# A change to a kernel

A Trainium2 kernel in Tile. Each change is traced through the code before it is run; then its result is given, and at the end why.

## The inputs

From the reference program:

~~~python
D_MODEL = 1024
BATCH = 1
SEQ = 1024
DEPTH = 2
CHUNK = 64
Q_BLOCK = 128
ROPE_THETA = 500000.0
NORM_EPS = 1e-6
N_MIXERS = 2
DA_HEADS = 8
DA_HEAD_DIM = D_MODEL // (2 * DA_HEADS)
DA_ROT = DA_HEAD_DIM // 4
MLA_HEADS = 16
MLA_Q_RANK = 384
MLA_KV_RANK = 256
MLA_NOPE = 64
MLA_ROPE = 32
MLA_V = 64
FFN_HIDDEN = 2816
CONV_WIDTH = 3
N_DA_LAYERS = (DEPTH + N_MIXERS - 1) // N_MIXERS
N_MLA_LAYERS = DEPTH // N_MIXERS
kernel_name = "hybrid_diffattn_mla_convffn"
_drawn_inputs = setup_inputs
def setup_inputs(seed: int = 0) -> dict:
    key = jax.random.key(seed)
    ks = jax.random.split(key, 24)
    f32 = jnp.float32
    def nrm(k, shape, scale):
        return jax.random.normal(k, shape, f32) * scale
    def gain(k, shape):
        return 1.0 + 0.01 * jax.random.normal(k, shape, f32)
    mla_in = MLA_Q_RANK + MLA_KV_RANK + MLA_ROPE
    return {
        "x": jax.random.normal(ks[0], (BATCH, SEQ, D_MODEL), f32),
        "attn_norm_g": gain(ks[1], (DEPTH, D_MODEL)),
        "ffn_norm_g": gain(ks[2], (DEPTH, D_MODEL)),
        "da_w_qkv": nrm(ks[3], (N_DA_LAYERS, D_MODEL, 3 * D_MODEL), D_MODEL ** -0.5),
        "da_lam_q1": nrm(ks[4], (N_DA_LAYERS, DA_HEAD_DIM), 0.1),
        "da_lam_k1": nrm(ks[5], (N_DA_LAYERS, DA_HEAD_DIM), 0.1),
        "da_lam_q2": nrm(ks[6], (N_DA_LAYERS, DA_HEAD_DIM), 0.1),
        "da_lam_k2": nrm(ks[7], (N_DA_LAYERS, DA_HEAD_DIM), 0.1),
        "da_subln_g": gain(ks[8], (N_DA_LAYERS, 2 * DA_HEAD_DIM)),
        "da_w_o": nrm(ks[9], (N_DA_LAYERS, D_MODEL, D_MODEL), D_MODEL ** -0.5),
        "mla_w_in": nrm(ks[10], (N_MLA_LAYERS, D_MODEL, mla_in), D_MODEL ** -0.5),
        "mla_q_norm_g": gain(ks[11], (N_MLA_LAYERS, MLA_Q_RANK)),
        "mla_kv_norm_g": gain(ks[12], (N_MLA_LAYERS, MLA_KV_RANK)),
        "mla_w_uq": nrm(ks[13], (N_MLA_LAYERS, MLA_Q_RANK, MLA_HEADS * (MLA_NOPE + MLA_ROPE)), MLA_Q_RANK ** -0.5),
        "mla_w_ukv": nrm(ks[14], (N_MLA_LAYERS, MLA_KV_RANK, MLA_HEADS * (MLA_NOPE + MLA_V)), MLA_KV_RANK ** -0.5),
        "mla_w_o": nrm(ks[15], (N_MLA_LAYERS, MLA_HEADS * MLA_V, D_MODEL), (MLA_HEADS * MLA_V) ** -0.5),
        "ffn_w_up": nrm(ks[16], (DEPTH, D_MODEL, 2 * FFN_HIDDEN), D_MODEL ** -0.5),
        "ffn_conv_w": nrm(ks[17], (DEPTH, CONV_WIDTH, 2 * FFN_HIDDEN), CONV_WIDTH ** -0.5),
        "ffn_conv_b": nrm(ks[18], (DEPTH, 2 * FFN_HIDDEN), 0.01),
        "ffn_w_down": nrm(ks[19], (DEPTH, FFN_HIDDEN, D_MODEL), FFN_HIDDEN ** -0.5),
        "final_norm_g": gain(ks[20], (D_MODEL,)),
    }
def setup_inputs(seed=0):
    import zlib
    import numpy as np
    out = dict(_drawn_inputs(seed))
    spreads = {}
    factors = {'attn_norm_g': 3.952,
     'ffn_norm_g': 6.366,
     'da_subln_g': 7.177,
     'mla_q_norm_g': 8.0,
     'mla_kv_norm_g': 21.677,
     'ffn_conv_b': 6.612,
     'final_norm_g': 34.883}
    for name, (base, spread) in spreads.items():
        noise = np.random.default_rng([zlib.crc32(name.encode()), seed]).standard_normal(out[name].shape)
        drawn = base * np.exp(spread * noise) if base else spread * noise
        out[name] = __import__('jax').numpy.asarray(drawn.astype(out[name].dtype))
    for name, factor in factors.items():
        out[name] = (out[name] * factor).astype(out[name].dtype)
    return out
~~~

## The kernel

This version passes the check below. Parts that the changes do not touch are left out, as marked.

~~~python
from contextlib import ExitStack
from types import SimpleNamespace
import numpy as np
import concourse.bass as bass
import concourse.tile as tile
from concourse import mybir
from concourse.masks import make_identity
F32 = mybir.dt.float32
F32R = mybir.dt.float32r
AF = mybir.ActivationFunctionType
ALU = mybir.AluOpType
AX = mybir.AxisListType
PSUM = bass.MemoryType.PSUM
DRAM = bass.MemoryType.DRAM
P = 128
S = 1024
D = 1024
NT = S // P
KD = D // P
# ... lines 20 to 30 left out
NF = FFN // P
def blocks(n, step=512):
    return [(a, min(step, n - a)) for a in range(0, n, step)]
class Ring:
    def __init__(self, k, *places):
        self.k, self.places, self.n = k, places, 0
    def __call__(self, shape, dt=F32):
        place = self.places[self.n % len(self.places)]
        self.n += 1
        return self.k.at(place, shape, dt)
class Trunk:
    def __init__(self, tc, ctx, a):
# ... lines 43 to 46 left out
        self.mem = pool("mem")
        self.ps = pool("ps", space=PSUM)
        self.dr = pool("dr", space=DRAM)
        self.n = 0
        for kind, count, size in (("s", 14, 2048), ("u", 16, 1024), ("h", 14, 512)):
            for i in range(count):
                self.at(f"{kind}{i}", [P, size])
    def name(self, s):
        self.n += 1
        return f"{s}_{self.n}"
    def t(self, pool, tag, shape, bufs, dt=F32):
        return pool.tile(shape, dt, tag=tag, bufs=bufs, name=self.name(tag))
# ... lines 59 to 64 stand in the diff
            piece = piece.bitcast(dt)
        if len(shape) == 3:
            piece = piece.rearrange("p (a b) -> p a b", b=shape[2])
        return piece
    def ring(self, *places):
        return Ring(self, *places)
# ... lines 71 to 76 stand in the diff
        return self.t(self.ps, "S", [P, 1024], 2)
    def bank(self, tag="b"):
        return self.t(self.ps, tag, [P, 512], 1 if tag == "u" else 3)
    def mm3(self, out, lh, ll, rh, rl, first, last, onto=False):
        mm = self.nc.tensor.matmul
        mm(out, lh, rl, start=first, stop=False, skip_group_check=onto)
        mm(out, lh, rh, start=False, stop=False, skip_group_check=onto)
        mm(out, ll, rh, start=False, stop=last, skip_group_check=onto)
    def hi(self, out, src, eng=None):
        if eng is self.nc.vector:
            eng.tensor_copy(out, src)
        else:
            self.nc.scalar.copy(out, src)
    def lo(self, out, src, hi, eng=None):
        (eng or self.nc.vector).tensor_sub(out, src, hi.bitcast(F32))
    def fetch(self, src, w):
        raw = self.raw([P, w])
        self.nc.sync.dma_start(raw, src)
        return raw
    def split(self, place, raw, eng=None):
        w = self.at(place, [P, 2, raw.shape[-1]], F32R)
        self.hi(w[:, 0, :], raw)
        self.lo(w[:, 1, :], raw, w[:, 0, :], eng or self.nc.gpsimd)
        return w[:, 0, :], w[:, 1, :]
    def scale(self, x, s, eng):
        if eng == "A":
# ... lines 103 to 105 left out
    def rstd(self, x, junk, n):
        return self.root(self.squares(x, junk), n)
    def squares(self, x, junk):
        s = self.stat()
        self.nc.scalar.activation(junk, x, AF.Square, accum_out=s)
        return s
    def root(self, s, n):
        nc, r = self.nc, self.stat()
        nc.vector.tensor_scalar(s, s, 1.0 / n, EPS, ALU.mult, ALU.add)
        nc.gpsimd.tensor_tensor(r, s, self.mhalf, ALU.pow)
        return r
# ... lines 117 to 125 left out
    def turn_blocks(self, src, dst):
        n = src.shape[-1] // P
        ps = self.bank()
        for k in range(n):
            self.nc.tensor.transpose(ps[:, k * P : (k + 1) * P], src[:, k * P : (k + 1) * P], self.ident)
        v = ps[:, : n * P].rearrange("p (k s) -> p k s", s=P)
        self.hi(dst(0), v)
        self.lo(dst(1), v, dst(0))
    def gain(self, place, src):
        g = self.at(place, [P, src.shape[-1]])
        self.nc.sync.dma_start(g, src.partition_broadcast(P))
        return g
# ... lines 138 to 140 left out
        self.ident = c("ident", [P, P])
# ... lines 142 to 168 left out
    def rope(self, ring, acc, cos, sin, half_rot, rows=P):
# ... lines 170 to 177 left out
    def turn(self, ring, p, probs):
        out = []
        for g in range(p + 1):
            ps = self.bank()
            which = [(0, 0), (0, 1), (1, 0), (1, 1)] if g < p else [(0, 0), (0, 1), (1, 1)]
            for j, (kb, t) in enumerate(which):
                k = (2 * g + kb) * P
                self.nc.tensor.transpose(ps[:, j * P : (j + 1) * P], probs[t][:, k : k + P], self.ident)
            m = len(which) * P
            x = ring([P, 2, 512], F32R)
            h, l = x[:, 0, :], x[:, 1, :]
            self.hi(h[:, :m], ps[:, :m])
            self.lo(l[:, :m], ps[:, :m], h[:, :m])
            out.append((h, l))
        return out
    @staticmethod
    def key_blocks(p, pt):
        for kb in range(2 * p + 2):
            last = kb == 2 * p + 1
# ... lines 197 to 199 left out
    def run(gen, n=None):
        while gen and (n is None or n > 0):
            try:
                next(gen[0])
            except StopIteration:
                gen.pop(0)
                continue
            if n is not None:
                n -= 1
# ... lines 209 to 234 left out
    def diff_attention(self, o_d, prefetch):
# ... lines 236 to 238 left out
        self.raw = self.ring(*self.cut("s13"))
# ... lines 240 to 255 left out
        def split_w(h, which):
            if h < DA_HEADS:
                raw = raws.pop((h, which))
# ... lines 259 to 299 left out
        def prepare(t):
            h, p = divmod(t, 4)
            if p == 0:
                split_w(h + 1, 1)
                fetch_w(h + 1, 0)
            if p == 1:
                split_w(h + 1, 0)
                fetch_w(h + 1, 2)
            if p == 2:
                split_w(h + 1, 2)
            if p == 3:
                fetch_w(h + 2, 1)
            if h + 1 == DA_HEADS:
                prefetch()
        def units(t):
            h, p = divmod(t, 4)
            todo = [[(h, 1, 1), (h, 2, 1)], [(h, 0, 1), (h + 1, 1, 0)], [(h + 1, 0, 0)], [(h + 1, 2, 0)]][p]
            return [unit(*u) for u in todo if u[0] < DA_HEADS]
        self.steps(lambda t: DaStep(self, R, *divmod(t, 4), heads, o_d), units, prepare, 4 * DA_HEADS)
    def da_unit(self, R, H, W, which, half, hd, tab):
# ... lines 320 to 336 left out
        lo, up = slice(0, 64), slice(64, 128)
# ... lines 338 to 343 left out
        else:
            qh, ql = hd["q"][half] = R.qh([P, 2, 512], F32R), R.ql[half]
            for c, own, other in ((0, lo, up), (1, up, lo)):
                self.hi(qh[own, c], r[own])
                self.hi(qh[other, c], r[own])
                self.lo(ql[c][own], r[own], qh[own, c], nc.gpsimd)
    PAIRS = [(q, q + 4) for q in range(4)]
    def project(self, i, ks, W, o_d, os, raw):
        nc = self.nc
        s = slice(i * P, (i + 1) * P)
        o = raw([P, 4, P])
        nc.sync.dma_start(o, o_d[ks[0] : ks[0] + 4, :, s].rearrange("k p s -> p k s"))
        oh, ol = (os([P, 4, P], F32R) for _ in range(2))
        self.hi(oh, o)
        self.lo(ol, o, oh, nc.gpsimd)
        def into(y, b):
            for j, k in enumerate(ks):
                self.mm3(y, oh[:, j, :], ol[:, j, :], W[k][0][:, b : b + 512], W[k][1][:, b : b + 512], j == 0, j == 3)
        return into
    def project_first(self, W, o_d, os, x_src, at, early):
        nc = self.nc
        X = [None] * NT
        for q, pair in enumerate(self.PAIRS):
            for i in pair:
                X[i] = at(q, i)
                nc.sync.dma_start(X[i], x_src[i * P : (i + 1) * P, :])
                into = self.project(i, range(0, 4), W, o_d, os, self.raw)
                if q < early:
                    for b in (0, 512):
                        y = self.bank("u")
                        into(y, b)
                        nc.vector.tensor_add(X[i][:, b : b + 512], X[i][:, b : b + 512], y)
                else:
                    y = self.big()
                    for b in (0, 512):
# ... lines 379 to 483 stand in the diff
        W, raws, made, srcs = {}, {}, {}, {}
        done = SimpleNamespace(hi=0, lo=0)
        def fetch(f):
            if f < NF:
                raws[f] = [self.fetch(a["ffn_up"][layer, half * NF + f], D) for half in range(2)]
        def sum_of(f, name):
            (gate, val) = raws[f]
            if (f, name) not in made:
                x, y, op = {
                    "S1": lambda: (val[:, first], val[:, rest], ALU.add),
                    "S2": lambda: (sum_of(f, "S1"), gate[:, first], ALU.subtract),
                    "S3": lambda: (gate[:, first], val[:, first], ALU.subtract),
                    "S4": lambda: (gate[:, rest], sum_of(f, "S2"), ALU.subtract),
                }[name]()
                made[f, name] = sums([P, 512])
                nc.vector.tensor_tensor(made[f, name], x, y, op)
            return made[f, name]
        def high(upto):
            while done.hi <= upto:
                n = done.hi
                done.hi += 1
                f = n // 7
                if f >= NF:
                    continue
                name = order(n)[0]
                gate, val = raws[f]
                src = {"A11": gate[:, first], "A12": gate[:, rest], "A22": val[:, rest]}.get(name)
                srcs[n] = sum_of(f, name) if src is None else src
                W[n] = ring([P, 2, 512], F32R)
                self.hi(W[n][:, 0, :], srcs[n])
        def low(upto, eng=None):
            while done.lo <= upto:
                n = done.lo
                done.lo += 1
                if n // 7 < NF:
                    self.lo(W[n][:, 1, :], srcs.pop(n), W[n][:, 0, :], eng)
        def prepare(upto):
            for n in range(done.hi, upto + 1):
                high(n)
                low(n, nc.gpsimd)
        def products(n, out, cols, onto=False):
            w, t = W[n], T[order(n)[1]]
            for k in range(4):
                wh, wl = (w[:, part, k * P : (k + 1) * P] for part in range(2))
                rh, rl = (t[part][:, k, cols] for part in range(2))
                self.mm3(out, wh, wl, rh, rl, k == 0 and not onto, k == 3, onto)
        def conv(f, u):
            t = [None, None]
            cv = [self.conv[layer][:, half * NF + f, :] for half in range(2)]
            def base(half):
                t[half] = self.at(pl.t[half], [P, S])
                nc.scalar.activation(t[half], u[half], AF.Identity, bias=cv[half][:, 3:4], scale=cv[half][:, 2:3])
            def tap(half, back):
                w = cv[half][:, 2 - back : 3 - back]
                nc.vector.scalar_tensor_tensor(t[half][:, back:], u[half][:, : S - back], w, t[half][:, back:], ALU.mult, ALU.add)
            def silu():
                nc.scalar.activation(t[0], t[0], AF.Silu)
            def gated():
                nc.vector.tensor_mul(u[0], t[0], t[1])
            def store():
# ... lines 544 to 551 stand in the diff
        outs = {}
        for j, cols in self.FIRST:
            name = order(j)[0]
            out = outs.get(j, bank.get(name))
            if out is None:
                out = outs[j] = self.bank("u")
            products(j, out[:, cols], cols)
            now, then = late.pop(0) if late else (lambda: None, lambda: None)
            if cols.stop == 512:
                if name == "A11":
                    u = gate, val = [self.at(place, [P, S]) for place in pl.u[:2]]
                    nc.scalar.copy(val[:, first], out)
                elif name == "S2":
                    add(gate[:, rest], out, val[:, first])
                elif name == "S3":
                    add(val[:, rest], out, gate[:, rest])
                    add(gate[:, rest], bank["S1"], gate[:, rest])
                elif name == "A12":
                    add(gate[:, first], out, val[:, first])
                elif name == "A22":
                    add(val[:, first], out, val[:, rest])
                    add(val[:, rest], bank["S1"], val[:, rest])
                if j == 6:
                    add(gate[:, rest], bank["S4"], gate[:, rest])
            now()
            then()
            if j == 6 and cols.stop == 512:
                region.__exit__(None, None, None)
            upto = ahead.pop(0)
            if upto == 7 and 1 not in raws:
                fetch(1)
            prepare(upto)
        region = self.tc.manual_schedule(engines={mybir.EngineType.PE, mybir.EngineType.DVE, mybir.EngineType.Activation})
        region.__enter__()
        before = conv(0, u)
        before.base(1)
        closing = None
        for f in range(1, NF):
            X = Y = Z = V = None
            u = gate, val = [self.at(place, [P, S]) for place in (pl.u[2:] if f % 2 else pl.u[:2])]
            for j in range(7):
                n = 7 * f + j
                if j == 0:
                    X = self.bank()
                elif j == 1:
                    Y = self.bank()
                elif j == 2:
                    two = self.big()
                    Z, V = two[:, first], two[:, rest]
# ... lines 601 to 643 left out
        pieces = [[closing, tap(1, 1)], [lambda: before.base(0), tap(1, 2)], [tap(0, 1)], [tap(0, 2), before.silu], [], [before.gated, before.store]]
        return pieces, region
    DOWN = {"M5": ("S1", "T1"), "M1": ("A11", "B11"), "M3": ("S4", "B22"), "M2": ("A12", "B21"), "M7": ("S3", "T3"),
            "M6": ("S2", "T2"), "M4": ("A22", "T4")}
    GROUPS = [(range(1, 6), ("M5", "M1", "M3", "M2", "M7", "M6", "M4")), (range(6, 11), ("M5", "M1", "M3", "M2", "M6", "M7", "M4"))]
    ONTO = {"M3": "M5", "M2": "M1", "M4": "M7"}
    SUMMED = {"M5": "C22", "M1": "U", "M3": "C12", "M2": "C11", "M7": "C22", "M6": "U", "M4": "C21"}
    SUMS = {
# ... lines 652 to 659 left out
    def down(self, layer, pl, g_d, x_d, done, ahead):
        nc, a = self.nc, self.a
        ring, temps = self.ring(*pl.down), self.ring(*[f"h{i}" for i in (9, 8, 3, 0, 5, 6, 7, 4, 1, 2)])
        first, rest = slice(0, 512), slice(512, 1024)
        todo = [(n, (m, *self.DOWN[m]), j) for n, (group, order) in enumerate(self.GROUPS) for m in order for j in group]
        places, blocks, made, ops = {}, {}, {}, {}
# ... lines 666 to 670 left out
        def fetch(j, name):
            unit, half = self.LIE[name if j < 6 else self.LIE2[name]]
            k = (j - 1) % 5, unit
            if k not in places:
                place = pl.units[unit][k[0]]
# ... lines 676 to 678 left out
        def value(j, name):
            if name not in self.SUMS:
                return blocks[j, name]
            if (j, name) not in made:
                x, y, op, place = self.SUMS[name]
# ... lines 684 to 687 left out
        def sums(i):
# ... lines 689 to 692 left out
        def high(i):
            if i < len(todo):
                n, (m, *names), j = todo[i]
                w = ops[m, j] = ring([P, 4, 512], F32R)
                for part, name in zip((0, 2), names):
                    self.hi(w[:, part, :], value(j, name))
        def low(i):
            if i >= len(todo):
                return
            n, (m, *names), j = todo[i]
            w = ops[m, j]
            for part, name in zip((0, 2), names):
                self.lo(w[:, part + 1, :], value(j, name), w[:, part, :])
            if n == 0:
                for name in self.NEXT.get(m, []):
                    fetch(j + 5, name)
            elif j == self.GROUPS[1][0][-1]:
                ahead(m, pl)
        at = SimpleNamespace(low=0)
# ... lines 712 to 718 left out
        X, raws, plain = [], [], []
# ... lines 720 to 775 left out
        before, region = yield
# ... lines 777 to 816 left out
        def evict(n, m, *qs):
            name = self.SUMMED[m]
            for q in qs or range(4):
                x, y = C[name][q], banks[m][q]
                if n == 0 and m == "M1":
                    nc.scalar.copy(x, y)
                else:
                    nc.vector.tensor_add(x, x, y)
# ... lines 825 to 832 left out
        for n, (group, names) in enumerate(self.GROUPS):
            last = n + 1 == len(self.GROUPS)
            for x, m in enumerate(names):
                if m in self.ONTO:
                    banks[m] = banks[self.ONTO[m]]
                elif (x + n) % 2 == 0:
                    two = [self.big() for _ in range(2)]
                    banks[m] = [s[:, cols] for s in two for cols in (first, rest)]
                else:
                    banks[m] = [self.bank("b") for _ in range(3)] + [self.bank("u")]
                if last and m == "M4":
                    break
                for j in group:
                    for q in range(4):
                        products(banks[m][q], n, m, j, q, group)
                    if j == group[-1]:
                        evict(n, m)
                        if last and m == "M6":
                            for t in (0, 1) if layer == 0 else range(4):
                                sum_up(t)
                                step("squares", t)
                    advance(i + DEPTH - 1)
                    if last and m == "M7" and j in group[1:3] and layer == 0:
                        step("root", j - group[1])
                    if last and m == "M7" and j != group[0] and layer == 1:
                        step("root", j - group[1])
                    i += 1
        def last(q):
            for j in group:
                products(banks[m][q], n, m, j, q, group)
        if layer == 0:
            def ready(i):
                sum_up(i)
                step("squares", i)
                step("root", i)
                step("norm", i)
            def after(i):
                def go():
                    step("turn", i)
                    if i + 1 < NT:
                        ready(i + 1)
                return go
            last(0)
            ahead("first", pl)
# ... lines 877 to 888 stand in the diff
            ahead("third", pl)
            yield [after(i) for i in range(2, NT)]
            return
        for x, q in enumerate(self.LAST):
            last(q)
            if x == 0:
                sum_up(4, 6)
                step("norm", 0, 1)
            elif x == 1:
                sum_up(5, 7)
                step("norm", 2)
            elif x == 2:
                step("norm", 3)
            evict(n, m, q)
            step("squares", 4 + q)
            if x:
                step("root", 4 + self.LAST[x - 1])
                step("norm", 4 + self.LAST[x - 1])
        step("root", 7)
        step("norm", 7)
        region.__exit__(None, None, None)
        yield []
    PACKS = [[("q", j), ("kv", 2 * j), ("kv", 2 * j + 1)] for j in range(4)] + [[("q", 4), ("q", 5)], [("q", 6), ("q", 7)]]
    def mla_input(self, W, hts, turns, v_d, heads_of):
        nc, a = self.nc, self.a
        where = {}
        for (wh, wl), blocks_of in zip(W, self.PACKS):
# ... lines 916 to 921 left out
        g = [self.gain("h8", a["mla_g"][:Q_RANK]), self.gain("h9", a["mla_g"][Q_RANK:])]
        cq, cq2, ckv = [[], []], [[], []], [[], []]
        def latent_tiles(half):
            for x, place in zip((cq, ckv), (("s2", "s3"), ("s6", "s7"))[half]):
                pieces = self.at(place, [P, 4, 512], F32R)
# ... lines 927 to 935 left out
        late = SimpleNamespace()
        def latents(i):
# ... lines 938 to 942 left out
            nat = nats([P, 672])
# ... lines 944 to 949 left out
        def turn(i, nat):
            half = i // 4
            s = slice((i % 4) * P, (i % 4 + 1) * P)
            ps = self.bank()
            for j in range(3):
                nc.tensor.transpose(ps[:, j * P : (j + 1) * P], nat[:, j * P : (j + 1) * P], self.ident)
            v = ps.rearrange("p (k s) -> p k s", s=P)
            for dst, src in ((cq, v[:, 0:2]), (cq2, v[:, 2])):
                h, l = (x[half][:, s] if dst is cq2 else x[half][:, :, s] for x in dst)
                self.hi(h, src)
                self.lo(l, src, h)
            ps = self.bank()
            for j in range(2):
                nc.tensor.transpose(ps[:, j * P : (j + 1) * P], nat[:, (3 + j) * P : (4 + j) * P], self.ident)
            nc.tensor.transpose(ps[:MLA_ROPE, 256:384], nat[:, 640:672], self.ident)
            v = ps[:, :256].rearrange("p (k s) -> p k s", s=P)
            self.hi(ckv[0][half][:, :, s], v)
            self.lo(ckv[1][half][:, :, s], v, ckv[0][half][:, :, s])
            nc.scalar.copy(kp[half][:, s], ps[:MLA_ROPE, 256:384])
# ... lines 969 to 988 left out
        nat = {}
# ... lines 990 to 1014 left out
    def mla_heads(self, cT, kT, v_d, o_d):
# ... lines 1016 to 1018 left out
        W, V, raws = {}, {}, {}
# ... lines 1020 to 1028 left out
        def split_w(p):
            raw = raws["w"]
# ... lines 1031 to 1055 left out
        def k_unit(p, half):
# ... lines 1057 to 1062 left out
            for j in range(2):
                k = heads[2 * p + j]["k"] = kT[(2 * p + j) % 4]
                src = acc[j * 64 : j * 64 + 64]
# ... lines 1066 to 1075 left out
        def first(half):
            self.run([u() for u in pair_units(0)[half::2]])
        def prepare(t):
            p, u = divmod(t, 8)
            if t == 0:
                fetch_w(1)
            if t == 1:
                split_w(1)
            for at, ahead, f in ((2, 1, fetch_v), (4, 1, split_v), (5, 2, fetch_w), (7, 2, split_w)):
                if u == at and p + ahead < pairs:
                    f(p + ahead)
            if t >= 4 * MLA_HEADS - 10:
                prefetch[0]()
# ... lines 1089 to 1096 left out
        def rest(step):
# ... lines 1098 to 1102 left out
        return SimpleNamespace(first=first, rest=rest)
class Step:
# ... lines 1105 to 1107 left out
    def turn(self):
        self.pt = self.k.turn(self.R.pT, self.p, self.probs)
class DaStep(Step):
# ... lines 1111 to 1113 left out
    def scores(self, j):
# ... lines 1115 to 1122 left out
        for c in range(2):
            if c == 0 or not one:
                ps = k.big()
# ... lines 1126 to 1160 left out
        half = p // 2
        self.last = ("o", half) in self.hd
# ... lines 1163 to 1186 left out
class MlaStep(Step):
# ... lines 1188 to 1191 left out
    def scores(self, j):
# ... lines 1193 to 1204 left out
        nc.vector.tensor_reduce(nm, sc, axis=AX.X, op=ALU.max, negate=True)
# ... lines 1206 to 1212 left out
    def product(self):
        k, nc, h, p = self.k, self.k.nc, self.h, self.p
        cols = slice((p % 2) * 256, (p % 2 + 1) * 256)
        half = p // 2
        first = ("o", half) not in self.hd
        if first:
            self.hd["o", half] = self.R.o([64, 512])
        t = self.hd["o", half]
        o = k.bank("u")[:, :256]
# ... lines 1222 to 1225 left out
        nc.scalar.copy(t[:, cols], o[64:128])
        nc.vector.tensor_add(t[:, cols], t[:, cols], o[0:64])
        if not first:
            nc.scalar.dma_start(self.dst, t)
    def finish(self):
        pass
def kernel_body(tc, a, out):
    with ExitStack() as ctx:
        k = Trunk(tc, ctx, a)
        nc = tc.nc
        k.constants()
        dram = lambda name, shape: k.dr.tile(shape, F32, name=name)
        o_d = [dram(f"o_d{l}", [KD, P, S]) for l in range(2)]
        v_d = dram("v_d", [KD, P, NT, P])
        x_d = [dram(f"x_d{l}", [S, D]) for l in range(3)]
        g_d = [dram(f"g_d{l}", [NF, P, S]) for l in range(2)]
# ... lines 1242 to 1254 stand in the diff
                while raws:
                    W.append(k.split(places[len(W)], raws.pop(0), nc.vector if len(W) % 2 else None))
                while len(W) + len(raws) < KD and len(raws) < 2:
                    i = len(W) + len(raws)
                    raws.append(k.fetch(w_o[i * P : (i + 1) * P, :], D))
            def finish():
                while raws or len(W) < KD:
                    step()
            return step, finish
        W = []
        step, finish = prefetcher(a["da_w_o"], W, slots(*range(8)))
        k.diff_attention(o_d[0], step)
        finish()
        first = {}
        def at(q, i):
            if i == q:
                first[q] = k.cut(f"s{8 + q}")
            return first[q][i // 4]
        X = k.project_first(W, o_d[0], k.ring(*k.cut("s12", 512)), a["x"], at, 2)
        k.raw = k.ring("u14", "u15")
        pl = SimpleNamespace(
            T=dict(B11=slots(0, 1), B21=slots(2, 3), B22=slots(8, 9), T1=slots(12, 13), T2=slots(10, 11), T3=slots(4, 5), T4=slots(6, 7)),
            w=units(12, 13, 11, 10, 0, 1), sums=halves(9, 10, 11, 3, 8, 0), tmp=halves(1, 2, 4, 5, 6, 7), u=units(8, 9, 2, 3), t=units(6, 7),
# ... lines 1278 to 1288 stand in the diff
        in_raws = []
        def fetch_in(j, w, place):
            in_raws.append(k.at(place, [P, w]))
            nc.sync.dma_start(in_raws[-1], a["mla_w_in"][j][:, :w])
        def part_in(hi, lo, j):
            raw = in_raws[j]
            W_in.append([k.at(place, [P, raw.shape[-1]], F32R) for place in (hi, lo)])
            k.hi(W_in[-1][0], raw)
            k.lo(W_in[-1][1], raw, W_in[-1][0], nc.gpsimd)
        def ahead(m, pl):
            if m == "M7":
                more.g = k.gain("u12", a["attn_norm_g"][1])
                for j, place in enumerate((s8[1](), s9[1](), "u4", "u5")):
                    fetch_in(j, 960, place)
            if m == "M4":
                fetch_in(4, 768, "u14")
                fetch_in(5, 768, "u15")
                k.raw = k.ring("u14", "u15")
            if m == "first":
# ... lines 1308 to 1312 left out
            if m == "third":
                part_in("u4", "u5", 4)
                part_in(*k.cut("s8"), 5)
        def done(i, x):
            st = SimpleNamespace()
            def squares():
                nc.sync.dma_start(x_d[1][i * P : (i + 1) * P, :], x)
                if i in (0, 2):
                    more.junk = k.at(("u0", "u13")[i // 2], [P, D])
                if i == 4:
                    more.junk = k.at("h11", [P, D], mybir.dt.bfloat16)
                st.s = k.squares(x, more.junk)
            def root():
                st.r = k.root(st.s, D)
            def norm():
                nc.vector.scalar_tensor_tensor(x, x, st.r, more.g, ALU.mult, ALU.mult)
            def turn():
                ht = ht_ring([P, 2, KD, P], F32R)
                hts.append(ht)
                for k0 in (0, 4):
# ... lines 1333 to 1339 stand in the diff
        step, finish = prefetcher(a["mla_w_o"], W, slots(2, 3, 6, 7, 12, 8, 0, 1))
        heads.rest(step)
        finish()
        places = iter(units(2, 3, 4, 5, 12, 13, 10, 11))
        X = k.project_first(W, o_d[1], k.ring(*halves(0, 1, 2, 3)), x_d[1], lambda q, i: k.at(next(places), [P, D]), 0)
        pl = SimpleNamespace(
            T=dict(B11=slots(4, 9), B21=slots(10, 11), B22=slots(5, 13), T1=slots(6, 7), T2=slots(2, 3), T3=slots(12, 8), T4=slots(0, 1)),
            w=units(6, 7, 9, 8, 2, 3), sums=halves(9, 10, 11, 3, 8, 0), tmp=halves(1, 2, 4, 5, 6, 7), u=units(0, 1, 12, 13), t=units(10, 11),
# ... lines 1348 to 1358 stand in the diff
            def squares():
                st.s = k.squares(x, more.junk)
            def root():
                st.r = k.root(st.s, D)
            def norm():
                y = y_ring([P, D])
                if i in (0, 2):
                    nc.scalar.mul(y, x, st.r)
                    nc.gpsimd.tensor_mul(y, y, more.g)
                else:
                    nc.vector.scalar_tensor_tensor(y, x, st.r, more.g, ALU.mult, ALU.mult)
                nc.sync.dma_start(out[i * P : (i + 1) * P, :], y)
            return SimpleNamespace(squares=squares, root=root, norm=norm, turn=lambda: None)
        def ahead(m, pl):
            if m == "M7":
# ... lines 1374 to 1380 stand in the diff
    return np.cos(ang).astype(np.float32), np.sin(ang).astype(np.float32)
def layouts(x, attn_norm_g, ffn_norm_g, da_w_qkv, da_lam_q1, da_lam_k1, da_lam_q2, da_lam_k2,
            da_subln_g, da_w_o, mla_w_in, mla_q_norm_g, mla_kv_norm_g, mla_w_uq, mla_w_ukv,
            mla_w_o, ffn_w_up, ffn_conv_w, ffn_conv_b, ffn_w_down, final_norm_g):
    c = np.ascontiguousarray
    tok = lambda t: t.reshape(NT, P, -1)
    a = {"x": c(x[0]), "attn_norm_g": attn_norm_g, "ffn_norm_g": ffn_norm_g}
    w = da_w_qkv[0].reshape(KD, P, 3, DA_HEADS, P)
    a["da_wqkv"] = c(w.transpose(3, 2, 1, 0, 4).reshape(DA_HEADS, 3, P, D))
    a["lam"] = c(np.stack([da_lam_q1[0], da_lam_k1[0], da_lam_q2[0], da_lam_k2[0]]))
    a["g_sub"] = c(da_subln_g[0].reshape(P, 1))
    a["da_w_o"] = c(da_w_o[0])
# ... lines 1393 to 1406 left out
    a["mla_wuv"] = c(kv[..., 64:].reshape(KV_RANK, D))
    up = ffn_w_up.reshape(2, KD, P, 2 * NF, P)
    a["ffn_up"] = c(up.transpose(0, 3, 2, 1, 4).reshape(2, 2 * NF, P, D))
# ... lines 1410 to 1416 left out
    tab[0, :DA_ROT] = np.concatenate([cos, cos], 1).T
# ... lines 1418 to 1437 left out
~~~

## The check

Each version is built for the chip and then run in the instruction-level simulator with its race detector on. The run must end, and the outputs must be finite and agree with the reference within bounds. A version can fail by a data race, a semaphore race, a deadlock, NaN or inf, wrong values, a read of memory that it has not written, or a refusal by the build. The simulator fills memory that was never written with NaN and refuses most reads of bytes that still belong to an earlier tile. Tile gives a tile its slot at its first write; tiles of one tag take their slots in the order in which the code first writes them, while other ready work may be reordered; a deadlock over slots is found when the kernel is built.

## Change 1, to the kernel above

~~~diff
--- before.py
+++ after.py
@@ -59,6 +59,8 @@
     def at(self, place, shape, dt=F32):
         if isinstance(place, str):
             return self.t(self.mem, place, shape, 1, dt)
+        if callable(place):
+            place = place()
         size = int(np.prod(shape[1:]))
         piece = place[: shape[0], :size]
         if dt != F32:
@@ -71,6 +73,14 @@
     def cut(self, place, size=1024):
         tile = self.at(place, [P, 2048])
         return [tile[:, i : i + size] for i in range(0, 2048, size)]
+    def pieces(self, place, size=1024):
+        cut = []
+        def piece(i):
+            if not cut:
+                tile = self.at(place, [P, 2 * size])
+                cut.extend(tile[:, x : x + size] for x in (0, size))
+            return cut[i]
+        return [lambda: piece(0), lambda: piece(1)]
     def stat(self, w=1):
         return self.t(self.sm, f"st{w}", [P, w], 16)
     def big(self):
@@ -379,105 +389,117 @@
                         into(y[:, b : b + 512], b)
                     nc.vector.tensor_add(X[i], X[i], y)
         return X
-    def project_rest(self, W, o_d, os, X, at, x_d, g, junk, places, nat, more):
+    def project_rest(self, W, o_d, os, X, at, x_d, g, junk, places, short, long):
         nc = self.nc
-        T = {}
-        sums = {}
+        T, raw, bank, lows, r = {}, {}, {}, {}, {}
         first, rest = slice(0, 512), slice(512, 1024)
-        def sub(name, q, eng):
-            a, b = (X[i] for i in self.PAIRS[q])
-            if name == "T1":
-                sums[q] = nat([P, 512])
-                eng.tensor_sub(sums[q], b[:, first], a[:, first])
-            elif name == "T2":
-                eng.tensor_sub(sums[q], b[:, rest], sums[q])
-            elif name == "T4":
-                eng.tensor_sub(sums[q], a[:, rest], sums[q])
-            else:
-                sums["T3", q] = more([P, 512])
-                eng.tensor_sub(sums["T3", q], b[:, rest], b[:, first])
-        def turn(name, q):
+        def parts_of(name, q):
             if name not in T:
                 T[name] = [self.at(place, [P, 4, 512], F32R) for place in places[name]]
-            a, b = (X[i] for i in self.PAIRS[q])
-            src = {"B11": a[:, first], "B21": a[:, rest], "B22": b[:, rest], "T3": sums.get(("T3", q))}.get(name)
-            if src is None:
-                src = sums[q]
-            s = slice(q * P, (q + 1) * P)
-            self.turn_blocks(src, lambda part: T[name][part][:, :, s])
-        v, gp = nc.vector, nc.gpsimd
+            return [x[:, :, q * P : (q + 1) * P] for x in T[name]]
+        def turn(name, q, tag="b"):
+            src = X[self.PAIRS[q][name in ("B12", "B22")]][:, rest if name in ("B21", "B22") else first]
+            ps = bank[name, q] = self.bank(tag)
+            for k in range(4):
+                nc.tensor.transpose(ps[:, k * P : (k + 1) * P], src[:, k * P : (k + 1) * P], self.ident)
+            if name == "B12":
+                raw[name, q] = short([P, 512])
+                nc.scalar.copy(raw[name, q], ps)
+                return
+            v = ps.rearrange("p (k s) -> p k s", s=P)
+            hi, lo = parts_of(name, q)
+            self.hi(hi, v)
+            lows[name, q] = lambda eng: self.lo(lo, v, hi, eng)
+        def sub(name, q):
+            x, y = {"T1": ("B12", "B11"), "T2": ("B22", "T1"), "T3": ("B22", "B12"), "T4": ("B21", "T2")}[name]
+            x, y = (raw.get((z, q), bank.get((z, q))) for z in (x, y))
+            raw[name, q] = (short if name == "T1" else long)([P, 512])
+            nc.vector.tensor_sub(raw[name, q], x, y)
+        def high(name, q):
+            v = raw[name, q].rearrange("p (k s) -> p k s", s=P)
+            hi, lo = parts_of(name, q)
+            self.hi(hi, v)
+            lows[name, q] = lambda eng: self.lo(lo, v, hi, eng)
+        def low(name, q, eng=None):
+            lows.pop((name, q))(eng)
+        def parts(name, q, eng=None):
+            high(name, q)
+            low(name, q, eng)
+        def add(i, y):
+            x, X[i] = X[i], at(i, X[i])
+            nc.vector.tensor_add(X[i], x, y)
+            nc.sync.dma_start(x_d[i * P : (i + 1) * P, :], X[i])
+            r[i] = self.squares(X[i], junk)
+        def root(i):
+            r[i] = self.root(r[i], D)
         def norm(i):
             nc.vector.scalar_tensor_tensor(X[i], X[i], r.pop(i), g, ALU.mult, ALU.mult)
-            if i >= 4:
-                sub("T1", i - 4, v if i == 7 else gp)
-        def turns(*which):
-            for x in which:
-                turn(*x)
-        def half(n):
-            if n < 2:
-                return
-            i = tiles[n - 2]
-            q = i % 4
-            if i < 4:
-                turns(("B11", q), ("B21", q))
-                if q:
-                    turns(("B22", q - 1))
-            else:
-                turns(("T1", q))
-                sub("T2", q, gp)
-                if q == 0:
-                    sub("T3", q, gp)
+        gp = nc.gpsimd
         tiles = [i for pair in self.PAIRS for i in pair]
-        r = {}
         ready = self.project(tiles[0], range(4, 8), W, o_d, os, self.raw)
-        region = self.tc.manual_schedule(engines={mybir.EngineType.PE, mybir.EngineType.DVE})
+        region = self.tc.manual_schedule(engines={mybir.EngineType.PE, mybir.EngineType.DVE, mybir.EngineType.Pool})
         region.__enter__()
         for n, i in enumerate(tiles):
             into, y = ready, self.big()
             into(y[:, :512], 0)
-            half(n)
             if n + 1 < NT:
                 ready = self.project(tiles[n + 1], range(4, 8), W, o_d, os, self.raw)
+            if n == 7:
+                yield
+            q = n // 2 - 1
+            if n >= 2 and n % 2 == 0:
+                turn("B11", q)
+                low("B11", q)
+                if q:
+                    turn("B22", q - 1)
+                    low("B22", q - 1)
+                    sub("T2", q - 1)
+                    sub("T3", q - 1)
+            elif n >= 2:
+                turn("B21", q, "b" if q == 2 else "u")
+                turn("B12", q)
+                low("B21", q)
+                sub("T1", q)
+                parts("T1", q, gp)
             into(y[:, 512:], 512)
             if n >= 1:
                 norm(tiles[n - 1])
-            x, X[i] = X[i], at(i, X[i])
-            nc.vector.tensor_add(X[i], x, y)
-            nc.sync.dma_start(x_d[i * P : (i + 1) * P, :], X[i])
-            squares = self.squares(X[i], junk)
+            if n == 6:
+                yield
+            add(i, y)
             if n < NT - 1:
-                r[i] = self.root(squares, D)
-        for q in (1, 2):
-            sub("T3", q, gp)
-        def root7():
-            r[7] = self.root(squares, D)
-        def after(of, *subs):
-            return lambda: turns(*of), lambda: [x() if callable(x) else sub(*x) for x in subs]
+                if n >= 4 and n % 2 == 0:
+                    sub("T4", q - 1)
+                root(i)
+        def run(*todo):
+            def go():
+                for f, *of in todo:
+                    f(*of)
+            return go
+        none = lambda: None
         late = [
-            after([], root7),
-            after([("B11", 3), ("B21", 3)], lambda: norm(7)),
-            after([("B22", 2)]),
-            after([]),
-            after([("T1", 3), ("B22", 3)], ("T2", 3, v), ("T3", 3, gp)),
-            after([("T2", 0)], ("T4", 0, gp)),
-            after([("T2", 1)], ("T4", 1, gp)),
-            after([("T2", 2)], ("T4", 2, gp)),
-            after([("T2", 3), ("T3", 0)], ("T4", 3, v)),
-            after([("T3", 1), ("T3", 2)]),
-            after([("T3", 3), ("T4", 0)]),
-            after([("T4", 1), ("T4", 2)]),
-            after([("T4", 3)]),
-            after([]),
-            after([]),
+            (run((turn, "B22", 2)), run((low, "B22", 2), (root, 7), (sub, "T2", 2), (sub, "T3", 2), (norm, 7))),
+            (run((turn, "B11", 3)), run((low, "B11", 3), (sub, "T4", 2))),
+            (none, run((parts, "T2", 0, gp), (parts, "T2", 1, gp))),
+            (run((turn, "B21", 3)), run((low, "B21", 3))),
+            (none, run((parts, "T2", 2))),
+            (run((turn, "B12", 3)), run((sub, "T1", 3), (parts, "T1", 3))),
+            (run((turn, "B22", 3)), run((low, "B22", 3), (sub, "T2", 3), (parts, "T2", 3), (parts, "T3", 0, gp), (parts, "T3", 1, gp))),
+            (none, run((sub, "T3", 3), (sub, "T4", 3), (parts, "T3", 2))),
+            (none, run((parts, "T3", 3))),
+            (none, run((parts, "T4", 0, gp), (parts, "T4", 1, gp))),
+            (none, run((parts, "T4", 2))),
+            (none, run((parts, "T4", 3))),
         ]
-        return T, late, region
+        yield T, late, region
     ORDER = [("A11", "B11"), ("S2", "T2"), ("S3", "T3"), ("S1", "T1"), ("A12", "B21"), ("A22", "T4"), ("S4", "B22")]
     ORDER0 = [("A11", "B11"), ("A12", "B21"), ("S1", "T1"), ("S4", "B22"), ("S2", "T2"), ("S3", "T3"), ("A22", "T4")]
     FIRST = [(j, slice(256 * half, 256 * half + 256)) for j, half in (
-        (0, 0), (1, 0), (0, 1), (1, 1), (2, 0), (3, 0), (2, 1), (3, 1), (4, 0), (4, 1), (5, 0), (5, 1), (6, 0), (6, 1))]
-    def up(self, layer, T, pl, g_d, late, region, follow):
+        (0, 0), (1, 0), (2, 0), (3, 0), (0, 1), (1, 1), (2, 1), (3, 1), (4, 0), (4, 1), (5, 0), (5, 1), (6, 0), (6, 1))]
+    def up(self, layer, begun, pl, g_d, follow):
         nc, a = self.nc, self.a
         add = nc.vector.tensor_add
+        next(begun)
         ring, sums, tmp, self.raw = self.ring(*pl.w), self.ring(*pl.sums), self.ring(*pl.tmp), self.ring(*pl.raw)
         order = lambda n: (self.ORDER if n >= 7 else self.ORDER0)[n % 7]
         first, rest = slice(0, 512), slice(512, 1024)
@@ -544,8 +566,12 @@
                 nc.scalar.dma_start(g_d[f], u[0])
             return SimpleNamespace(base=base, tap=tap, silu=silu, gated=gated, store=store)
         fetch(0)
+        prepare(1)
+        next(begun)
         prepare(3)
-        late.pop(0)[1]()
+        T, late, region = next(begun)
+        for x in late.pop(0):
+            x()
         ahead = [3, 3, 3, 3, 4, 5, 6, 7, 8, 8, 8, 9, 9, 10]
         one, two = self.big(), self.big()
         bank = dict(S1=one[:, first], S3=one[:, rest], A22=two[:, first], S4=two[:, rest], A12=two[:, first])
@@ -877,12 +903,12 @@
             step("norm", 0, 1)
             last(2)
             step("turn", 0)
-            evict(n, m, 0)
             ahead("second", pl)
             last(1)
+            evict(n, m, 0)
             step("turn", 1)
+            last(3)
             evict(n, m, 2, 1)
-            last(3)
             ready(2)
             evict(n, m, 3)
             region.__exit__(None, None, None)
@@ -1242,13 +1268,6 @@
         units = lambda *ids: [f"u{i}" for i in ids]
         slots = lambda *ids: [f"s{i}" for i in ids]
         halves = lambda *ids: [f"h{i}" for i in ids]
-        def pieces(slot):
-            cut = []
-            def piece(i):
-                if not cut:
-                    cut.extend(k.cut(slot))
-                return cut[i]
-            return [lambda: piece(0), lambda: piece(1)]
         def prefetcher(w_o, W, places):
             raws = []
             def step():
@@ -1278,11 +1297,12 @@
             raw=units(14, 15, 4, 5),
             down=slots(0, 1, 4, 5, 13, 12, 10, 11), X=slots(2, 3, 6, 7),
         )
-        s8, s9 = pieces("s8"), pieces("s9")
+        s8, s9 = k.pieces("s8"), k.pieces("s9")
         pl.units = [["u12", s8[1], s9[1], "u6", "u7"], units(4, 8, 0, 5, 9), ["u1", "u11", "u14", s8[0], "u2"], ["u13", "u10", "u15", s9[0], "u3"]]
-        T, late, region = k.project_rest(
-            W, o_d[0], k.ring(*halves(0, 1, 2, 3)), X, lambda i, x: k.at(f"u{i}", [P, D]), x_d[0],
-            k.gain(pl.u[1], a["ffn_norm_g"][0]), k.at(pl.u[0], [P, D]), pl.T, k.ring(*halves(4, 5, 6, 7)), k.ring(*halves(8, 0, 1, 2)))
+        rest = k.project_rest(
+            W, o_d[0], k.ring(*halves(0, 1, 2, 3)), X, lambda i, x: k.at(f"u{(12, 11, 2, 3, 13, 10, 6, 7)[i]}", [P, D]), x_d[0],
+            k.gain(pl.u[1], a["ffn_norm_g"][0]), k.at(pl.u[0], [P, D]), pl.T, k.ring(*halves(4, 5)),
+            k.ring(*halves(6, 7, 8, 12, 13), *k.pieces("u4", 512), *k.pieces("u5", 512)))
         W_in, hts = [], []
         more = SimpleNamespace()
         ht_ring = k.ring(*slots(4, 5, 13, 0, 1, 10, 11, 12))
@@ -1333,7 +1353,7 @@
                     k.turn_blocks(x[:, k0 * P : (k0 + 4) * P], lambda part: ht[:, part, k0 : k0 + 4, :])
             return SimpleNamespace(squares=squares, root=root, norm=norm, turn=turn)
         follow = k.down(0, pl, g_d[0], x_d[0], done, ahead)
-        turns = follow.send(k.up(0, T, pl, g_d[0], late, region, follow))
+        turns = follow.send(k.up(0, rest, pl, g_d[0], follow))
         k.raw = k.ring("u14", "u15")
         heads = k.mla_input(W_in, hts, turns, v_d, lambda cT, kT: k.mla_heads(cT, kT, v_d, o_d[1]))
         W = []
@@ -1348,11 +1368,12 @@
             raw=units(14, 15, 4, 5),
             down=slots(4, 9, 12, 8, 6, 7, 2, 3), X=slots(10, 11, 0, 1),
         )
-        s5, s13 = pieces("s5"), pieces("s13")
+        s5, s13 = k.pieces("s5"), k.pieces("s13")
         pl.units = [["u6", s5[1], s13[1], "u10", "u11"], units(4, 0, 2, 5, 1), ["u3", "u9", "u14", s5[0], "u12"], ["u7", "u8", "u15", s13[0], "u13"]]
-        T, late, region = k.project_rest(
-            W, o_d[1], k.ring(*halves(0, 1, 2, 3)), X, lambda i, x: x, x_d[2],
-            k.gain(pl.u[1], a["ffn_norm_g"][1]), k.at(pl.u[0], [P, D]), pl.T, k.ring(*halves(4, 5, 6, 7)), k.ring(*halves(8, 0, 1, 2)))
+        rest = k.project_rest(
+            W, o_d[1], k.ring(*halves(0, 1, 2, 3)), X, lambda i, x: x if i % 4 > 1 else k.at(f"u{(6, 9, 7, 8)[i // 4 * 2 + i % 4]}", [P, D]), x_d[2],
+            k.gain(pl.u[1], a["ffn_norm_g"][1]), k.at(pl.u[0], [P, D]), pl.T, k.ring(*halves(4, 5)),
+            k.ring(*halves(6, 7, 8, 12, 13), *k.pieces("u4", 512), *k.pieces("u5", 512)))
         y_ring = k.ring(*units(11, 2, 0, 1, 4, 5, 14, 15))
         def done(i, x):
             st = SimpleNamespace()
@@ -1374,7 +1395,7 @@
                 more.g = k.gain("u6", a["final_g"])
                 more.junk = k.at("u10", [P, D])
         follow = k.down(1, pl, g_d[1], x_d[2], done, ahead)
-        follow.send(k.up(1, T, pl, g_d[1], late, region, follow))
+        follow.send(k.up(1, rest, pl, g_d[1], follow))
 def rope_table(rot):
     inv = np.float32(500000.0) ** (-np.arange(0, rot, 2, dtype=np.float32) / np.float32(rot))
     ang = np.arange(S, dtype=np.float32)[:, None] * inv[None, :].astype(np.float32)
~~~

### Trace

1. The diff, hunk by hunk.
 - `at` accepts a callable place.
 - `pieces` becomes a method that cuts a slot at its first use.
 - `project_rest` becomes a generator. It turns B11, B21, B12 and B22 before the norm's results are combined, and subtracts turned data. Its rings are `short` (h4, h5) and `long` (h6, h7, h8, h12, h13, u4 halves, u5 halves). Pool joins the manual schedule.
 - `late` holds 12 entries of pairs, and `FIRST` is reordered.
 - `up` takes `begun` and calls `next` three times.
 - `down` moves `evict` calls around `last`.
 - `kernel_body` has new places for X and new calls.

2. Generator protocol. The yields fall at n == 7 (before the turns), at n == 6 (after `norm`), and at the end. In time order n=6 comes first: `next(begun)` at the head of `up` runs n=0..6 up to the yield after `norm(tiles[5])`. The second `next` finishes n=6 and enters n=7 up to its yield. The third runs to `yield T, late, region`. Three yields meet three `next` calls, and the unpacking matches.

3. `self.raw` is rebound. `up` sets `self.raw = self.ring(*pl.raw)` after the first `next`. At n=6 `ready = self.project(tiles[7], ...)` ran before the yield and consumed the old ring. At n=7 no project is called, so no later `project` takes a wrong ring.

4. Turns by trip. At n=2, q=0: `turn("B11",0)` reads X[0], which was normed at n=1 (`norm(tiles[0])`). At n=3, q=0: B21 of X[0] and B12 of X[4]; X[4] is tiles[1], normed at n=2. At n=4: B11 of q=1 reads X[1]=tiles[2], normed at n=3; B22 q=0 reads X[4]. At n=7, q=2: X[2]=tiles[4] normed at n=5; X[6]=tiles[5] normed at n=6. Every source is normed first. For q=3, X[3]=tiles[6] is normed at n=7, X[7] in late entry 0, and B12 of 3 comes in entry 5. No source precedes its norm.

5. The sums. T1 = B12−B11, T2 = B22−T1, T3 = B22−B12, T4 = B21−T2. These equal the old b.first−a.first, b.rest−T1, b.rest−b.first and a.rest−T2. `raw.get` takes precedence over `bank`. For T1, x=raw B12 in SBUF and y=bank B11 in PSUM: one PSUM input. T2: bank B22 and raw T1. T3: bank B22 and raw B12. T4: bank B21 and raw T2. Each has one PSUM input, which the PSUM page's limit allows VectorE.

6. Pool and PSUM. `low(..., eng)` with Pool must not read PSUM. `parts(..., gp)` names T1, T2, T3, T4, whose `v` is `raw` in SBUF. B11, B21 and B22 use `low(name, q)` with None, so `eng or self.nc.vector`. Pool touches no PSUM.

7. Lifetimes of PSUM banks. Tag "S" has 2 buffers of two banks, "b" 3, "u" 1: eight banks. For q=0: B11 (n=2) is read by `sub("T1")` at n=3. B21 (n=3, "u") is read by T4, emitted at `n >= 4 and n % 2 == 0`, so T4 of q=0 at n=4. "b" order: B11_0, B12_0, B11_1, B22_0, B12_1, B11_2, B22_1, then at n=7 B21_2 as "b", B12_2. Late: B22_2, B11_3, B21_3, B12_3, B22_3. If slots are strictly rotated, a slot returns after three allocations, provided the old tile's reads are emitted no later.
 - B22_0 (n=4) takes B11_0's successor slot; B11_0's last read T1_0 was at n=3. B12_1 (n=5) follows B12_0, read by the copy at n=3. B11_2 (n=6) follows B11_1, read by T1_1 at n=5: turn emitted later. B22_1 follows B22_0, read at n=4. B21_2 follows B12_1. B12_2 (n=7) follows B11_2, whose last read is T1_2, which needs B12_2 itself.

8. Is that a deadlock? The list is indexed: b1 B11_0, b2 B12_0, b3 B11_1, b4 B22_0, b5 B12_1, b6 B11_2, b7 B22_1, b8 B21_2, b9 B12_2, with three slots. If free slots are taken from a pool, b9 needs any tile of b6, b7, b8 free. B22_1 (b7) is done after T3_1 at n=6, so it is free. Live at b9: B11_2, B21_2, B12_2, three. After T1_2, B11_2 is free. Then B22_2 in late 0 takes B12_2's or B11_2's slot. Live: B21_2, B22_2; T2, T3 free B22_2 in late 0. `turn("B11",3)` takes the third, then T4_2 frees B21_2. B21_3 is next, live B11_3, B21_3; B12_3, copied; T1_3 frees B11_3; B22_3 live with B21_3; T4_3 frees B21_3. Whether slots are strictly rotated is unknown. A tile pool described as "allocate slots from free pool" supports this count; strict rotation would make b9 wait on b6, whose release needs b9. The documented free pool settles it as no cycle.

9. "u" bank in `up`. `out = outs[j] = self.bank("u")` has one buffer. With the new `FIRST`, which j use "u"? Those where `bank.get(name)` is None: ORDER0 names A11 (0), A12 banked (1), S1 (2), S4 (3), S2 (4), S3 banked (5), A22 banked (6). So A11 and S2 are "u". A12, A22 share `two[:, first]`. The order is (0,0),(1,0),(2,0),(3,0),(0,1)...: one "u" open at a time, A11 copied at (0,1). S2 follows. No cycle.

10. Starting bits in shared banks. The j in progress together occupy different banks: `one` two halves, `two` two halves. S1 in one.first, S4 in two.rest, A12 in two.first. Each j's two column halves are successive `start` groups in one bank, finished before the other. A finished group keeps its data when the bits are cleared. A22 starts at j=6, after A12's add at j=1 cols 512.

11. Time of T operands. `products(0, cols 0:256)` reads T[B11] tiles q=0,1; A12 reads B21; S1 reads T1; S4 reads B22, q=0,1, all done. Then late entries pop after each product. `late.pop(0)` first is entry 0, before. After (0,0): entry 1 gives B11_3 (entry 1). After (1,0): entry 2, T2_0, T2_1. After (2,0): entry 3, B21_3. After (3,0): entry 4, T2_2. (0,1) reads B11 q=2,3: written. After it entry 5 writes T1_3. (1,1) reads B21 q=3, entry 3. After it entry 6: B22_3, T2_3, T3_0, T3_1. (2,1) reads T1, (3,1) reads B22 after entry 7. (4,0) reads T2 q=0,1: entry 2; (4,1) T2_2,3. (5,0) reads T3_0,1: entry 6; (5,1): T3_2 entry 7, T3_3 entry 8. Entry 9 (T4_0,1) is after (4,1), entry 10 after (5,0), entry 11 after (5,1). (6,0) and (6,1) read T4. All written before.

12. The `short` and `long` rings: `raw` slots. `short` alternates h4, h5: B12_0, T1_0, B12_1, T1_1, B12_2, T1_2, B12_3, T1_3. `short` B12_1 at n=5 reuses h4 after T3_0 at n=4; T1_1 reuses h5 after T2_0 at n=4. B12_2 at n=7 follows T3_1 at n=6. B12_3 in entry 5 follows T3_2 in entry 0. T1_3 follows T2_2. `long` gives T2_0 h6, T3_0 h7, T4_0 h8, T2_1 h12, T3_1 h13, T4_1 u4a, T2_2 u4b, T3_2 u5a, T4_2 u5b; then T2_3 h6, T3_3 h7, T4_3 h8. T2_3 at entry 6 needs h6: T2_0 parted in entry 2, T4_0 at n=4. T3_3 (entry 7) follows T3_0's parts (entry 6). T4_3 reuses h8 at entry 7, but T4_0's `parts` is in entry 9.

13. Does that close a cycle? `sub("T4", 3)` on VectorE writes h8's new tile, waiting for T4_0's readers: `high` on ScalarE and `low` on Pool in entry 9. Entry 7 continues with `(parts, "T3", 2)`, whose low runs on VectorE after the sub in the manual order. Entry 9's `hi` runs on ScalarE and the manual region inside `project_rest` covers PE, DVE and Pool only, with the `hi` of T4_0 needing T4's T tile alone. Its Pool `low` follows Pool's T3_1 `low`. None needs VectorE's later work, unless pool slots for `T["T4"]` do.

14. T4's tiles: layer 0 slots 6, 7; `T1=slots(12,13)`, `T4` first written at entry 9. Tile binds the same tag's tiles in code order, and slot h8's second tile is written in code before the reads of the first tile. In step 13 those reads come later in code: entry 9 after entry 7. The tag h8 has one buffer, and T4_0's release depends on all its accessors, entry 9 included. The VectorE sub waits for Scalar and Pool instructions. ScalarE queue order in the scheduler is free there, so ScalarE could run entry 9's high first. It writes s6/s7: were W's places freed? W uses slots 0..7 of `da_w_o`, with last reads at n=7's products; done by then on PE.

15. PE order: (4,0) and so on wait on nothing from VectorE's T4_3. VectorE blocked at T4_3 waits for Pool's entry 9 `low`. Pool in order: T2_0, T2_1, T3_0, T3_1, T4_0, T4_1, interleaved with `prepare`'s `low(n, nc.gpsimd)`, which is manual-ordered on Pool. `prepare(upto)` between entries 7 and 9 follows `ahead` = [3,3,3,3,4,5,6,7,8...]: after product 7 it is `prepare(7)` and after product 8 `prepare(8)`. Count entries: product p pops entry p+1, so entry 7 follows product 6 and entry 9 follows product 8. Between them Pool does `low(6)`, `low(7)`. W[6] is S4, whose `sum_of` runs `nc.vector.tensor_tensor` emitted after T4_3 on VectorE. By ORDER0, n=3 is S4, already made; n=4 S2, n=5 S3, n=6 A22. After product 6 `prepare(6)` gives A22, a raw source: no VectorE. After product 7 `prepare(7)`, f=1, n=7, is A11, raw.

16. Their ring slot: `ring` `pl.w` has six places, u12, u13, u11, u10, u0, u1. W[6] takes W[0]'s slot, whose reads are A11's products (0,1), product 4: done before. W[7] takes W[1]'s u13, read by product 5, (1,1). Product 5 needs B21_3's low, entry 3. So Pool reaches T4_0's `low` without VectorE's T4_3; `ahead` product 8's prepare comes after entry 9. Also the manual order includes Activation only in the later region. The wait resolves: T4_3 stalls until entry 9, not forever.

17. X and u4/u5. Layer 0 puts X[i] at u(12,11,2,3,13,10,6,7). W takes u12, u13, u11, u10 while X[0], X[4], X[1], X[5] are done: X[0] last read by B21_0 at n=3, X[4] by B22_0 at n=4, X[1] by B21_1 at n=5, X[5] by B22_1 at n=6. `prepare(1)` follows the first `next`, `prepare(3)` the second-stage call: u11 and u10 for W[2], W[3]. W[4], W[5] take u0 and u1, formerly u8/u9 for `junk`, `g` at `pl.u[0], pl.u[1]`. `pl.u=units(8,9,2,3)` holds X[2], X[3] later used from f=1. `prepare(3)` is emitted before the third `next`, where X[2], X[6] at u2, u6 are read; `sums`, halves 9,10,11,3,8,0, includes h8, and h3, h0 of the project ring. `sum_of` at n=2 (S1) takes h9, S4 (n=3) takes h10 through `S2`, `S1` first.

18. The `sums` tiles on h8: order of `sums` is S1 h9, then S4 needs S2: h10, S4 h11; S3 h3; next f: h8, h0. The fifth falls in f=1's n=8, S2 or its S1 first, so h8's next tile comes in `prepare(8)` after product 8 (entry 9), on VectorE. It waits on T4_3's reads: `parts T4_3` in entry 11, after product 10. This add of f=1 sits on VectorE in the manual order, ahead of entry 10's `low` T4_2 and entry 11's `low` T4_3, both VectorE with eng None.

19. `prepare(8)` runs after `ahead` pops its ninth value: indices 0..8 are 3,3,3,3,4,5,6,7,8. So n=8 is made after product 8. ORDER n=8 is S2, so `sum_of(1,"S2")` first makes S1 (val+val) at the fifth place, h8. Its write waits for T4_3's release; T4_3's `low` is emitted later on VectorE in the manual order. VectorE would wait on its own later instruction. Tag h8 has one buffer (`self.t(self.mem, place, shape, 1, dt)`). Does `sums` truly get four calls in f=0? Names S1, S4→S2, S3: S1, S2, S4, S3. `made` caches, so four calls. The fifth is h8.

20. Does h8 hold T4_3? `long` order of calls must be exact: n=4: T2_0, T3_0, then T4_0 after `add`: h6, h7, h8. n=6: T2_1 h12, T3_1 h13, T4_1 u4 piece 0. Entry 0: T2_2 u4 piece 1, T3_2 u5 piece 0. Entry 1: T4_2 u5 piece 1. Entry 6: T2_3, the tenth, h6. Entry 7: T3_3 h7, T4_3 h8. The ring has 5 + 2 + 2 = 9 places, so the tenth is h6 and the twelfth h8.

21. Index check of the pops. `late.pop(0)` in `up` before the loop removes entry 0. Product 0 pops entry 1; product 8 pops entry 9; product 10 pops entry 11, `parts T4_3`. Product 8's `prepare(8)` precedes. `sum_of(1,"S1")` writes h8 with T4_3 still to be read by later code on ScalarE (free) and VectorE (manual order). The later read needs VectorE to pass the blocked add.

22. The remaining `down` reorder moves only `evict` after `last`; each evicted q had its `last(q)` earlier, as q=0 after `last(0)`, 2 and 1 after their own. Nothing else is found there.

23. Weighing: every source, engine and bank order closes except h8. The riskiest access is the fifth `sums` tile, taken over T4_3 before its VectorE `low`. That order is fixed by the manual schedule, so a slot cycle at build is forecast; the doubt is whether the manual order is as strict as its name, whose definition is not printed.

Verdict before the run: it deadlocks (chance of passing: 30 in 100).

### Result

The version deadlocked.

~~~text
DeadlockException: Deadlock detected!
Tile u4_1178_5953 (needed by I-5954, InstDMACopy from kernel.py::104) is waiting for a slot of tag 'u4' of pool 'mem' (bufs=1); all of that tag's slots are held by u4_1139_5700.
Tile u5_1179_5955 (needed by I-5956, InstDMACopy from kernel.py::104) is waiting for a slot of tag 'u5' of pool 'mem' (bufs=1); all of that tag's slots are held by u5_1155_5777.
Tile u14_1241_6371 (needed by I-6372, InstDMACopy from kernel.py::104) is waiting for a slot of tag 'u14' of pool 'mem' (bufs=1); all of that tag's slots are held by u14_1195_6086.
Tile h8_1176_5932 (needed by I-5933, InstTensorTensor from kernel.py::417) is waiting for a slot of tag 'h8' of pool 'mem' (bufs=1); all of that tag's slots are held by h8_1112_5572.
Tile u15_1242_6373 (needed by I-6374, InstDMACopy from kernel.py::104) is waiting for a slot of tag 'u15' of pool 'mem' (bufs=1); all of that tag's slots are held by u15_1196_6088.
If the tiles on a line above must be live at the same time, raise bufs= for their tag or give some of them another tag.
  line 1455, in kernel: with tile.TileContext(nc, schedule_with_timeline_sim=True) as tc:
~~~

## Trying a fix

Line 417 is the subtraction in `sub`: `h8_1176` is T4 of pair 3, and `h8_1112`, T4 of pair 0, waits for `parts` in entry 9. Line 104 is `fetch`: after product 7, `fetch(1)` asks for u4 and u5, whose holders carry T4 of pairs 1 and 2. `prepare(7)` then puts W[7]'s low half on Pool. It reads that u4 data, yet precedes entry 9's Pool lows, which alone release u4. The new `long` places set this off. The u14 and u15 lines likely only follow. The same slip recurs on VectorE: `prepare(8)` needs u5 before entry 10, and h8 before entry 11 (steps 18 to 21). A repair can read T4 before these reuses. Moving the `late` entries does that and keeps the places and prefetch.

~~~diff
--- before.py
+++ after.py
@@ -487,7 +487,5 @@
             (run((turn, "B22", 3)), run((low, "B22", 3), (sub, "T2", 3), (parts, "T2", 3), (parts, "T3", 0, gp), (parts, "T3", 1, gp))),
             (none, run((sub, "T3", 3), (sub, "T4", 3), (parts, "T3", 2))),
-            (none, run((parts, "T3", 3))),
-            (none, run((parts, "T4", 0, gp), (parts, "T4", 1, gp))),
-            (none, run((parts, "T4", 2))),
+            (none, run((parts, "T3", 3), (parts, "T4", 0, gp), (parts, "T4", 1, gp), (parts, "T4", 2))),
             (none, run((parts, "T4", 3))),
         ]
~~~

Entry 8 runs before `fetch(1)`, so every reader of u4 and u5 precedes W[7]'s Pool low. Entry 9 finishes T4 of pair 3 before `prepare(8)` reuses h8. T4's slots last held output weights, read by trip 7, so earlier writing is safe; the shorter `late` list is guarded by `if late`. The remaining risk is another cycle in the left-out loop or in layer 1's different places, neither reached by the failed build. Chance of passing: 80 in 100.

The patched version passed the check.

The run confirms that both layers build and match; it was not run on a chip. The patch cures the fault for the check: the reads of T4 in `u4` and `u5` now precede `fetch(1)`, and those of T4_3 precede `prepare(8)`. T4_3 is still written over T4_0's `h8` before T4_0's reads in the code, but those reads no longer stand behind `low(7)` on Pool. It gives up the spread of the T4 reads over entries 9 to 11. "Alone release u4" overstates Pool's part: T4_1's `high` on ScalarE reads it too. The VectorE cycles were never run alone, and the u14 and u15 reading stays likely. "Neither reached by the failed build" is too strong for the loop: the u14 and u15 lines name fetches later than `fetch(1)`, so part of the left-out code was already waiting. No other printed place needs mending.

## Why change 1 failed

The deciding rule is the code's: `at` gives each named place one buffer, and `manual_schedule` keeps Pool and VectorE in code order. A fetch into a place waits for every read of its last tile, so none of those reads may stand on such an engine behind a use of the fetched data. Before the change `up` fetched into `u4` and `u5` too (`raw=units(14, 15, 4, 5)`), but the sums stayed in `h` tags.

On a chip. The build stops while the instructions are being ordered, so no program exists and nothing reaches a chip.

The trace in hindsight. The forecast of a deadlock was right, but by another cycle than the one reported: steps 18 to 21 blame the fifth `sums` tile behind T4_3, while the build stopped earlier. Their cycle also stands in the printed code but was not run alone; the patched version removes it, since T4_3 is read before `prepare(8)`.

Step 13 puts T4_0's Pool `low` behind T3_1's and leaves out `low(7)`, which stands between them and waits for `u4`, and step 16, "The wait resolves", is false. Step 11 says "Entry 9 (T4_0,1) is after (4,1)": it follows product 8, (4,0); entries 10 and 11 follow (4,1) and (5,0). Step 15's "W[6] is S4" is A22, as it then says. Step 17 calls u0 and u1 "formerly u8/u9"; these are different tags.

Step 15's "(4,0) and so on wait on nothing from VectorE's T4_3" holds only up to (5,0): (5,1) needs T3_2's `low`, which is behind T4_3 on VectorE, and (6,1) reads T4_3. Step 23, "every source, engine and bank order closes except h8", overlooks `u4` and `u5`.

Step 8 left slot rotation open and settled on the free pool; the message lists no PSUM tag.

To carry over. When a change lends a one-buffer tag to temporaries that a later fetch also uses, check that every read of the temporaries comes before the first use of the fetched data in each manually ordered engine's sequence.
